# A change to a kernel

A Trainium2 kernel in Tile. Each change is traced through the code before it is run; then its result is given, and at the end why.

## The inputs

From the reference program:

~~~python
D_MODEL = 2048
BATCH = 1
SEQ = 512
DEPTH = 1
DEC_BATCH = 8
DEC_SEQ = 1
PAST_LEN = 4096
PAGE_SIZE = 128
MIX_WIDTH = D_MODEL
DN_WIDTH = MIX_WIDTH // 2
DN_HEADS = 8
DN_HEAD_DIM = DN_WIDTH // DN_HEADS
CONV_W = 4
CHUNK = 64
POOL_WIDTH = MIX_WIDTH - DN_WIDTH
POOL_WINDOWS = (2, 4, 8, 16)
N_POOL_GROUPS = len(POOL_WINDOWS)
POOL_GROUP = POOL_WIDTH // N_POOL_GROUPS
POOL_BUF = max(POOL_WINDOWS) - 1
D_FF = -(-8 * D_MODEL // (3 * 256)) * 256
IN_COLS = 4 * DN_WIDTH + 2 * DN_HEADS + POOL_WIDTH
EPS = 1e-6
kernel_name = "hymba_gdn_pool_decoder_step"
_drawn_inputs = setup_inputs
def setup_inputs(seed: int = 0) -> dict:
    key = jax.random.key(seed)
    ks = jax.random.split(key, 20)
    f32 = jnp.float32
    def nrm(k, shape, scale):
        return jax.random.normal(k, shape, f32) * scale
    x_prompt = nrm(ks[0], (BATCH, SEQ, D_MODEL), 1.0)
    x_sample = nrm(ks[1], (DEC_BATCH, DEC_SEQ, D_MODEL), 1.0)
    state_delta = nrm(ks[2], (DEPTH, DEC_BATCH, DN_HEADS, DN_HEAD_DIM, DN_HEAD_DIM), DN_HEAD_DIM ** -0.5)
    state_conv = nrm(ks[3], (DEPTH, DEC_BATCH, CONV_W - 1, 3 * DN_WIDTH), 1.0)
    state_pool = nrm(ks[4], (DEPTH, DEC_BATCH, POOL_BUF, POOL_WIDTH), 1.0)
    norm_mix = 1.0 + nrm(ks[5], (DEPTH, D_MODEL), 0.02)
    w_in = nrm(ks[6], (DEPTH, D_MODEL, IN_COLS), D_MODEL ** -0.5)
    conv_w = nrm(ks[7], (DEPTH, CONV_W, 3 * DN_WIDTH), CONV_W ** -0.5)
    a_log = jnp.log(jax.random.uniform(ks[8], (DEPTH, DN_HEADS), f32, 1.0, 16.0))
    dt = jnp.exp(jax.random.uniform(ks[9], (DEPTH, DN_HEADS), f32, math.log(1e-3), math.log(1e-1)))
    dt_bias = dt + jnp.log(-jnp.expm1(-dt))
    dn_norm = 1.0 + nrm(ks[10], (DEPTH, DN_HEAD_DIM), 0.02)
    w_pool = nrm(ks[11], (DEPTH, N_POOL_GROUPS, POOL_GROUP, POOL_GROUP), POOL_GROUP ** -0.5)
    pool_scale = 1.0 + nrm(ks[12], (DEPTH, POOL_WIDTH), 0.1)
    w_out = nrm(ks[13], (DEPTH, MIX_WIDTH, D_MODEL), (2 * DEPTH * MIX_WIDTH) ** -0.5)
    norm_ffn = 1.0 + nrm(ks[14], (DEPTH, D_MODEL), 0.02)
    w_gate_up = nrm(ks[15], (DEPTH, D_MODEL, 2 * D_FF), D_MODEL ** -0.5)
    w_down = nrm(ks[16], (DEPTH, D_FF, D_MODEL), (2 * DEPTH * D_FF) ** -0.5)
    norm_final = 1.0 + nrm(ks[17], (D_MODEL,), 0.02)
    return {"x_prompt": x_prompt, "x_sample": x_sample,
            "state_delta": state_delta, "state_conv": state_conv, "state_pool": state_pool,
            "norm_mix": norm_mix, "w_in": w_in, "conv_w": conv_w, "a_log": a_log,
            "dt_bias": dt_bias, "dn_norm": dn_norm, "w_pool": w_pool, "pool_scale": pool_scale,
            "w_out": w_out, "norm_ffn": norm_ffn, "w_gate_up": w_gate_up, "w_down": w_down,
            "norm_final": norm_final}
def setup_inputs(seed=0):
    import zlib
    import numpy as np
    out = dict(_drawn_inputs(seed))
    spreads = {}
    factors = {'dn_norm': 8.0, 'norm_ffn': 5.457, 'norm_final': 2.816}
    for name, (base, spread) in spreads.items():
        noise = np.random.default_rng([zlib.crc32(name.encode()), seed]).standard_normal(out[name].shape)
        drawn = base * np.exp(spread * noise) if base else spread * noise
        out[name] = __import__('jax').numpy.asarray(drawn.astype(out[name].dtype))
    for name, factor in factors.items():
        out[name] = (out[name] * factor).astype(out[name].dtype)
    return out
~~~

## The kernel

This version passes the check below. Parts that the changes do not touch are left out, as marked.

~~~python
from contextlib import ExitStack
import concourse.bass as bass
import concourse.tile as tile
from concourse import mybir
from concourse._compat import with_exitstack
from concourse.masks import make_identity
F32 = mybir.dt.float32
F32R = mybir.dt.float32r
I32 = mybir.dt.int32
AF = mybir.ActivationFunctionType
ALU = mybir.AluOpType
AX = mybir.AxisListType
PSUM = bass.MemoryType.PSUM
DRAM = bass.MemoryType.DRAM
P = 128
# ... lines 16 to 18 left out
SEQ = 512
NTOK = NB + SEQ
H = 8
NCH = 4
# ... lines 23 to 27 left out
HALF = NTOK // 2
FP = FT // 2
SIZES = (7, 7, 8)
HG = 8
BUFS = {
    "ext": 2, "y": 1, "ys": 1, "g3": 3, "junk": 1, "ss": 2, "rr": 2, "nb": 1, "u": 1, "tm": 2, "xt_": 1, "uu": 2,
    "qts": 1, "fq": 2, "aq": 1, "vs": 2, "bt": 2, "tq": 1, "R": 2, "W": 2, "S": 2, "so": 2, "ro": 2, "s0": 2, "s2": 1, "kd": 4, "st": 2,
}
SKEW = 3
# ... lines 37 to 43 stand in the diff
        self.now += 1
        for i, tasks in enumerate(self.tracks):
            self.wait[i] -= 1
            while tasks and self.wait[i] <= 0 and self.now >= tasks[0][1]:
                n = next(tasks[0][0], None)
                if n is None:
                    tasks.pop(0)
                else:
                    self.wait[i] = n
    def finish(self, track):
        while self.tracks[track]:
            self.step()
@with_exitstack
def decoder_kernel(ctx, tc, x_prompt, x_sample, state_delta, state_conv, state_pool, norm_mix, w_in,
# ... lines 58 to 61 left out
    te, act, dve, pool, sp = nc.tensor, nc.scalar, nc.vector, nc.gpsimd, nc.sync
    const = ctx.enter_context(tc.tile_pool(name="const", bufs=1))
    dram = ctx.enter_context(tc.tile_pool(name="dram", bufs=1, space=DRAM))
    ps_mm = ctx.enter_context(tc.tile_pool(name="ps_mm", bufs=3, space=PSUM))
    ps_dn = ctx.enter_context(tc.tile_pool(name="ps_dn", bufs=5, space=PSUM))
    wpl = ctx.enter_context(tc.tile_pool(name="wpl", bufs=3))
    xs_ = ExitStack()
    xpl = xs_.enter_context(tc.tile_pool(name="xpl", bufs=1))
    mpl = ctx.enter_context(tc.tile_pool(name="mpl", bufs=1, side="right"))
    c1s = ExitStack()
    c1 = c1s.enter_context(tc.tile_pool(name="c1", bufs=1, side="right"))
# ... lines 73 to 93 left out
    mixb = mpl.tile([P, 8, NTOK], F32, name="mixb")
    mix = [mixa[:, k, :] for k in range(8)] + [mixb[:, k, :] for k in range(8)]
# ... lines 96 to 100 left out
    weave = Weave()
    def granule(view, k0, n, mcols, parts=None):
# ... lines 103 to 106 left out
        def load(ks=slice(0, n)):
            sp.dma_start(raw[:, :f].rearrange("p (k c) -> p k c", k=n)[:, ks, :], view[:, k0 + ks.start:k0 + ks.stop, :])
        def cut(eng, r=slice(0, f)):
# ... lines 110 to 118 left out
        else:
            parts.append((load, cut))
        return (hi[:, :f].rearrange("p (k c) -> p k c", k=n),
                lo[:, :f].rearrange("p (k c) -> p k c", k=n))
    def weights(view, K, parts=None):
# ... lines 124 to 127 left out
        for n in sizes:
            hi, lo = granule(view, k0, n, P, parts)
            for j in range(n):
                out.append((hi[:, j, :], lo[:, j, :]))
# ... lines 132 to 141 left out
    def product(w, hi, lo, evict, skew=SKEW):
# ... lines 143 to 147 left out
        for i in range(K + skew):
# ... lines 149 to 152 left out
            if i >= skew:
                step(acc, w, hi, lo, 1, i - skew)
                if i < K + skew - 1:
                    weave.step()
        finish(1)
        weave.step()
    def split(hi, lo, src):
        act.copy(hi, src)
        dve.tensor_tensor(lo, src, hi.bitcast(F32), op=ALU.subtract)
    def part(hk, half, k0=0, k1=8):
        return (mixa, mixb)[hk][:, k0:k1, HALF * half:HALF * half + HALF]
    def subtract(dst, a, b):
        n = dst.shape[1]
        for r in (slice(0, n // 2), slice(n // 2, n)):
            dve.tensor_tensor(dst[:, r, :], a[:, r, :], b[:, r, :], op=ALU.subtract)
# ... lines 168 to 172 left out
    def pow_mhalf(out, src):
        n = src.shape[0]
        pool.tensor_tensor(out, src, mhalf[:n, :src.shape[1]], op=ALU.pow)
# ... lines 176 to 192 left out
        return prm[:, 112 + k:113 + k]
    def nfin(k):
        return prm[:, 128 + k:129 + k]
    def pscale(k):
        return prm[:, 144 + k:145 + k]
    dnw = prm[:, 152:153]
    pres = ExitStack()
    pre = pres.enter_context(tc.tile_pool(name="pre", bufs=1))
    ccs = pre.tile([P, NB, 24], F32, name="ccs")
# ... lines 202 to 211 stand in the diff
            normed_out(ccs[:, :, t], acc, 0, NB, 0)
        else:
            normed_out(ext[:, 3 + 256:3 + 512], acc, 264, NTOK, 264)
    with tc.tile_pool(name="ph0", bufs=2) as ph0, tc.high_priority(offset=10 * AHEAD), tc.manual_schedule():
        pr0 = ph0.tile([KT, P], F32, name="pr0", bufs=1)
        pr1 = ph0.tile([112, P], F32, name="pr1", bufs=1)
        pr2 = ph0.tile([32, P], F32, name="pr2", bufs=1)
        wba_raw = ph0.tile([P, KT, 16], F32, name="wba_raw", bufs=1)
        ss0 = ph0.tile([P, 10], F32, name="ss0", bufs=1)
        rs0 = ph0.tile([P, 8], F32, name="rs0", bufs=1)
        sel = ph0.tile([P, NB], F32, name="sel", bufs=1)
        xts = [ph0.tile([P, D if ti else P], F32, name=f"xt{ti}", bufs=1) for ti in range(5)]
        def span(ti):
            return slice(NB + P * (ti - 1), NB + P * ti) if ti else slice(0, NB)
        def square_sums(ti, eng, cols=slice(0, D), j=0):
            src, out = xts[ti][:, cols], ss0[:, 2 * ti + j:2 * ti + j + 1]
            sq = ph0.tile([P, D // 2], mybir.dt.bfloat16, name=f"sq{j}", bufs=1)[:, :src.shape[1]]
            if eng is act:
                act.activation(sq, src, AF.Square, accum_out=out)
            else:
                dve.scalar_tensor_tensor(sq, src, 1.0, src, op0=ALU.mult, op1=ALU.mult, accum_out=out)
# ... lines 233 to 247 left out
        class Block:
            def __init__(self, ci, j):
                self.ci, self.k = ci, 2 * j
                self.cols = slice(NB + 256 * ci, NB + 256 * ci + 256)
                self.raw = (mixa, mixb)[j // 4][:, self.k % 8:self.k % 8 + 2, self.cols]
                self.hi = xh[:, self.k:self.k + 2, self.cols]
                self.lo = xl[:, self.k:self.k + 2, self.cols]
            def turn(self, ts=(0, 1)):
                if 0 in ts:
                    self.pt = pst()
                for kk in range(2):
                    for t in ts:
                        c = 256 * kk + P * t
                        te.transpose(self.pt[:, c:c + P],
                                     xts[1 + 2 * self.ci + t][:, (self.k + kk) * P:(self.k + kk + 1) * P], ident)
# ... lines 263 to 275 left out
        def load_x(ti):
            sp.dma_start(xts[ti], x_prompt[0][P * (ti - 1):P * ti, :])
# ... lines 278 to 281 left out
        hi3, lo3 = (ph0.tile([P, HG * P], F32R, name=f"{x}3", bufs=1) for x in ("hi", "lo"))
# ... lines 283 to 286 left out
        parts[0][0](slice(0, 2))
        load_x(2)
        parts[0][0](slice(2, HG))
# ... lines 290 to 293 left out
        sp.dma_start(raw3.rearrange("p (k c) -> p k c", k=HG), win_view(1024 + P)[:, HG:2 * HG, :])
        sp.dma_start(wba_raw, w_in[0].rearrange("(k p) c -> p k c", p=P)[:, :, 4096:4112])
        sp.dma_start(pr1[96:112, :], norm_ffn[0].rearrange("(t p) -> t p", p=P))
        sp.dma_start(pr1[0:96, :], conv_w[0].rearrange("i (t p) -> (i t) p", p=P))
        sp.dma_start(pr2[0:16, :], norm_final.rearrange("(t p) -> t p", p=P))
        sp.dma_start(pr2[16:24, :], pool_scale[0].rearrange("(t p) -> t p", p=P))
        sp.dma_start(pr2[24:25, :], dn_norm[0:1, :])
        sp.dma_start(adt[:, 0:H], a_log[0:1, :].broadcast_to([P, H]))
        sp.dma_start(adt[:, H:2 * H], dt_bias[0:1, :].broadcast_to([P, H]))
# ... lines 303 to 309 left out
        half = slice(0, D // 2), slice(D // 2, D)
# ... lines 311 to 318 left out
        def spill(kg):
            m, r = (mixa, mixb)[kg // 2], slice(4 * (kg % 2), 4 * (kg % 2) + 4)
# ... lines 321 to 327 left out
        for i in range(4):
            B[i].turn((0,))
        for h in range(2):
            act.copy((mixa, mixb)[h][:, :, 0:NB],
                     ptp[:, P:2 * P].rearrange("p (b k) -> p k b", k=KT)[:, 8 * h:8 * h + 8, :])
        square_sums(0, act, slice(0, P))
        xms = ph0.tile([P, KT, NB], F32, name="xms", bufs=1)
        for h in range(2):
            r = slice(8 * h, 8 * h + 8)
            dve.tensor_tensor(xms[:, r, :], (mixa, mixb)[h][:, :, 0:NB],
                              prm[:, 96 + 8 * h:104 + 8 * h].rearrange("p (k o) -> p k o", o=1)
                              .broadcast_to([P, 8, NB]), op=ALU.mult)
        act.copy(xh[:, :, 0:NB], xms)
        sb = ph0.tile([P, P], F32, name="sb", bufs=1)
# ... lines 342 to 344 left out
        parts[0][1](act, slice(0, 2 * P))
        parts[0][1](dve, slice(0, 2 * P))
        dgs, pbs = {1: diagonal(1)}, {}
        for i in range(4):
            B[i].turn((1,))
# ... lines 350 to 352 left out
        parts[0][1](act, slice(2 * P, HG * P))
        B[0].low()
        for i in range(17):
# ... lines 356 to 367 left out
            if i == 0:
                parts[0][1](dve, slice(2 * P, HG * P))
# ... lines 370 to 380 left out
            if i in (1, 3):
                parts[1][1](dve, slice(2 * P * (i - 1), 2 * P * (i + 1)))
# ... lines 383 to 397 left out
            if i + 4 < 16:
                B[i + 4].turn()
# ... lines 400 to 431 left out
    with ExitStack() as p1:
        p1.enter_context(tc.manual_schedule(engines={mybir.EngineType.PE}))
        gt = p1.enter_context(tc.tile_pool(name="gt", bufs=1))
        d1 = p1.enter_context(tc.tile_pool(name="d1", bufs=1))
        def d1tile(tag, shape, name, dtype=F32):
            return (pre if tag == "ext" else d1).tile(shape, dtype, tag=tag, name=name, bufs=BUFS[tag])
        def scratch(*tags):
            width = {"nb": 1024, "u": 1024}
            tiles = [[d1tile(t, [P, width.get(t, SEQ)], "sc_" + t), 0] for t in tags]
            def take(n):
                for x in tiles:
                    if x[1] + n <= x[0].shape[1]:
# ... lines 444 to 452 left out
        gcr_d = dram.tile([H, SEQ], F32, name="gcr_d")
        def gates():
            take = scratch("aq", "g3")
            bas = d1tile("s0", [32, NTOK], "bas")
            for c0, c1 in CHUNKS:
                pa = pst()[:32, :c1 - c0]
                for k in range(KT):
                    te.matmul(pa, wba[:, k, :], xh[:, k, c0:c1], start=(k == 0), stop=False)
                    te.matmul(pa, wba[:, k, :], xl[:, k, c0:c1], start=False, stop=(k == KT - 1))
                    if k % 8 == 7:
                        yield 1
                normed_out(bas[:, c0:c1], pa, c0, c1, c0)
            yield 2
# ... lines 466 to 470 left out
            with tc.high_priority(offset=AHEAD):
# ... lines 472 to 475 left out
                bt = take(80).rearrange("p (c j) -> p c j", c=5)
                dve.tensor_tensor(bt, bt2[:, :, 0:16], bt2[:, :, 16:32], op=ALU.add)
                al, db = adt[:, 0:H], adt[:, H:2 * H]
                eb = take(5 * H).rearrange("p (c h) -> p c h", c=5)
                dve.tensor_scalar(eb, bt[:, :, 0:8], -80.0, None, op0=ALU.max)
# ... lines 481 to 489 left out
                dve.tensor_tensor(ax, bt[:, :, 8:16], db.rearrange("p (o h) -> p o h", o=1).broadcast_to([P, 5, H]),
# ... lines 491 to 504 left out
                dve.scalar_tensor_tensor(gtok, ax, -1.0, al.rearrange("p (o h) -> p o h", o=1).broadcast_to([P, 5, H]),
                                         op0=ALU.mult, op1=ALU.mult)
            yield 20
# ... lines 508 to 511 left out
            te.matmul(pg[:, 64:96], ones, g4, start=True, stop=True)
            v3 = lambda a: a.rearrange("p (c h) -> p c h", c=NCH)
            dve.tensor_copy(gcs, v3(pg[:, 0:32]))
            act.activation(negc, v3(pg[:, 0:32]), AF.Exp)
            dve.tensor_scalar(negc, negc, -1.0, None, op0=ALU.mult)
            act.activation(edec, v3(pg[:, 32:64]), AF.Exp)
            act.activation(egl, v3(pg[:, 64:96]), AF.Exp)
            pr = pst()
            for c in range(NCH):
# ... lines 521 to 527 stand in the diff
            ds_ = take(2 * H * NB)[:NB].rearrange("p (a b) -> p a b", b=NB)
            dve.tensor_tensor(ds_, es.rearrange("p a (h o) -> p (a h) o", o=1).broadcast_to([NB, 2 * H, NB]),
                              ident[:NB, :NB].rearrange("p (o b) -> p o b", o=1).broadcast_to([NB, 2 * H, NB]),
                              op=ALU.mult)
            yield 4
            pe_ = pst()
            te.matmul(pe_[:, 0:128], ones[:NB, :], ds_.rearrange("p a b -> p (a b)"), start=True, stop=True)
            dve.tensor_copy(sgb.rearrange("p a h b -> p (a h b)"), pe_[:, 0:128])
        scv = gt.tile([P, 24, NB], F32, name="scv")
# ... lines 537 to 543 left out
        def load_rows(rows, tags):
            out = []
            r0 = 0
            for tag in tags:
                n = min(rows.shape[0] - r0, SEQ)
                if n < P:
                    nt = d1tile(tag, [P, P], "nt")
                    pool.dma_start(nt[:n, :], rows[r0:r0 + n, :])
                    out.append((r0, [nt[:n, :]]))
                else:
                    n = n // P * P
                    nt = d1tile(tag, [P, NCH, P], "nt")
                    pool.dma_start(nt[:, :n // P, :], rows[r0:r0 + n, :].rearrange("(j p) c -> p j c", p=P))
                    out.append((r0, [nt[:, j, :] for j in range(n // P)]))
                r0 += n
            return out
        def turned(dst, pieces):
            for r0, tiles in pieces:
                pt = pst()
                n = 0
                for t in tiles:
                    m = t.shape[0]
                    te.transpose(pt[:, n:n + m], t, ident[:m, :m])
                    n += m
                dve.tensor_copy(dst[:, r0:r0 + n], pt[:, :n])
                yield 1
        def states():
            take = scratch("u", "nb")
# ... lines 572 to 574 left out
            yield 10
            yield from turned(sct.rearrange("p b i t -> p (b i t)"), conv_rows)
            tm = take(192).rearrange("p (t b) -> p t b", t=24)
            for i in range(3):
                wv = prm[:, i * 24:(i + 1) * 24].rearrange("p (t o) -> p t o", o=1).broadcast_to([P, 24, NB])
# ... lines 580 to 587 left out
            yield from turned(spf, pool_rows)
# ... lines 589 to 601 left out
            sp.dma_start(nc_sample[0, :, 0:2, :], state_conv[0, :, 1:3, :])
            sp.dma_start(np_sample[0, :, 0:14, :], state_pool[0, :, 1:15, :])
        utfs = []
        for i in range(2):
            ut = gt.tile([P, 2, NCH, P], F32, name=f"utf{i}")
            pool.memset(ut, 0.0)
            utfs.append(ut)
        sck = gt.tile([P, H, 3, NCH], F32, name="sck")
        nd_d = dram.tile([H, 4, NCH, 32, 32], F32, name="nd_d")
        ud_d = dram.tile([H, 4, 2, NCH, 32, 32], F32, name="ud_d")
        def v3(a):
            return a.rearrange("p (c j) -> p c j", c=NCH)
        def bc3(a):
            return a.rearrange("p (c o) -> p c o", o=1).broadcast_to([P, NCH, P])
        def ck(c):
            return slice(P * c, P * (c + 1))
        def qkv_tile(sec, h, out, ext=None):
            t = sec * 8 + h
            if ext is None:
                ext = columns()
                product(weights(win_view(sec * 1024 + h * P), KT), xhk, xlk,
                        lambda ci, c0, c1, acc: to_columns(ext, t, ci, acc))
            y = d1tile("y", [P, SEQ], "y")
            dve.tensor_scalar(y, ext[:, 0:SEQ], cw(0, t), None, op0=ALU.mult)
            for i in range(1, 4):
                dve.scalar_tensor_tensor(y, ext[:, i:i + SEQ], cw(i, t), y, op0=ALU.mult, op1=ALU.add)
            act.activation(out, y, AF.Silu)
            pool.tensor_copy(ccp[:, :, t], ext[:, SEQ:SEQ + 3])
        tok_d = dram.tile([4, H, P, SEQ], F32, name="tok_d")
        def by_chunk(a):
            return a.rearrange("p (i c q) -> p c i q", i=4, c=NCH)
        def by_column(a):
            return a.rearrange("p (i q) -> p i q", i=4)
        def scaled(a, s):
# ... lines 636 to 658 stand in the diff
                                         op0=ALU.subtract, op1=ALU.min)
            act.activation(dm, dm, AF.Exp)
            return gcb, dm
        def squares(src, ss):
            junk = d1tile("junk", [P, P], "junk")
            for c in range(NCH):
                act.activation(junk, src[:, ck(c)], AF.Square, accum_out=ss[:, c:c + 1])
        def keys(h):
            kT, nn = mixb[:, h % 4, 0:SEQ], mixb[:, 4 + h % 4, 0:SEQ]
            _, dm = decay(h)
# ... lines 669 to 671 left out
            ss = d1tile("ss", [P, NCH], "ss")
            junk = d1tile("junk", [P, P], "junk")
            for c in range(NCH):
                dve.scalar_tensor_tensor(junk, gp_[:, ck(c)], 1.0, ident, op0=ALU.mult, op1=ALU.mult,
                                         accum_out=ss[:, c:c + 1])
            dve.tensor_scalar(ss, ss, EPS, None, op0=ALU.add)
            rr = d1tile("rr", [P, NCH], "rr")
            pow_mhalf(rr, ss)
            fk, ik, ad = sck[:, h, 0, :], sck[:, h, 1, :], sck[:, h, 2, :]
            dve.tensor_tensor(fk, rr, rr, op=ALU.mult)
            dve.tensor_tensor(fk, fk, btok[:, 0:4, h], op=ALU.mult)
            dve.tensor_tensor(ik, ss, rr, op=ALU.mult)
            dve.tensor_tensor(ad, fk, edec[:, :, h], op=ALU.mult)
            for c in range(NCH):
                dve.scalar_tensor_tensor(nn[:, ck(c)], gp_[:, ck(c)], fk[:, c:c + 1], dm[:, ck(c)],
                                         op0=ALU.mult, op1=ALU.mult)
            yield 6 if h < 3 else 2
# ... lines 689 to 705 stand in the diff
                w = 32 - t
                tm = d1tile("tm", [64, 256], "tm")
                tv = tm[:, 0:t * w].rearrange("p (s j) -> p s j", j=w)
# ... lines 709 to 718 stand in the diff
            fk, ik = sck[:, h, 0, :], sck[:, h, 1, :]
            utf = utfs[h % 2]
# ... lines 721 to 728 stand in the diff
            xt_ = d1tile("xt_", [P, NCH, 96], "xt_")
            act.copy(xt_, v3(xp)[:, :, 0:96])
            cur = d1tile("uu", [P, SEQ], "uu")
            pool.tensor_copy(v3(cur), udf)
            yield 2
            for it in range(3):
                yp = v3(pst())
                j = slice(32 * it + 32, P)
                for c in range(NCH):
                    te.matmul(yp[0:96, c, j], xt_[:, c, :], udf[:, c, j] if it == 0 else v3(cur)[:, c, j],
                              start=True, stop=True)
                dve.scalar_tensor_tensor(v3(cur)[0:96, :, j], yp[0:96, :, j], -1.0, udf[0:96, :, j],
                                         op0=ALU.mult, op1=ALU.add)
                if it == 0:
                    dve.tensor_tensor(v3(kd), v3(kd), bc3(sck[:, h, 2, :]), op=ALU.mult)
                if it == 2:
                    gq_ = pst()
                    for c in range(NCH):
                        te.matmul(gq_[:, ck(c)], kT[:, ck(c)], qT[:, ck(c)], start=True, stop=True)
                    aq = d1tile("aq", [P, SEQ], "aq")
# ... lines 749 to 754 stand in the diff
            op_ = pst()
            S = None
            for c in range(NCH):
                if S is None:
                    R = by_chunk(vs)[:, c]
                else:
                    kp = pst()
                    te.matmul(kp[:, 0:P], kT[:, ck(c)], S, start=True, stop=True)
                    Rt = d1tile("R", [P, P], "R")
                    dve.scalar_tensor_tensor(by_column(Rt), by_column(kp[:, 0:P]), negc[:, c, h:h + 1],
                                             by_chunk(vs)[:, c], op0=ALU.mult, op1=ALU.add)
                    R = Rt
                    yield 2
# ... lines 768 to 771 left out
                yield 2
                dp = pst()
                te.matmul(dp[:, 0:P], kd[:, ck(c)], W, start=True, stop=True)
                S2 = d1tile("S", [P, P], "S")
                if S is None:
                    dve.tensor_copy(S2, dp[:, 0:P])
                else:
                    dve.scalar_tensor_tensor(S2, S, egl[:, c, h:h + 1], dp[:, 0:P], op0=ALU.mult, op1=ALU.add)
                    te.matmul(op_[:, ck(c)], qts[:, ck(c)], S, start=True, stop=False)
# ... lines 781 to 787 stand in the diff
                        act.activation(by_column(junk), by_chunk(qk)[:, j], AF.Square, accum_out=ss[:, j:j + 1])
                    dve.tensor_scalar(ss, ss, EPS, None, op0=ALU.add)
                    fq = d1tile("fq", [P, NCH], "fq")
                    pow_mhalf(fq, ss)
                    dve.tensor_scalar(fq, fq, float(P) ** -0.5, None, op0=ALU.mult)
            sp.dma_start(nd_prompt[0, 0, h], S)
            so = d1tile("so", [P, NCH], "so")
            squares(op_, so)
            ro = d1tile("ro", [P, NCH], "ro")
            dve.tensor_tensor(ro, fq, fq, op=ALU.mult)
            dve.tensor_tensor(so, so, ro, op=ALU.mult)
            dve.tensor_scalar(so, so, 1.0 / P, EPS, op0=ALU.mult, op1=ALU.add)
            pow_mhalf(ro, so)
# ... lines 801 to 811 stand in the diff
            smp["take"] = take
            ys = take(192).rearrange("p (t b) -> p t b", t=24)
            dve.tensor_tensor(ys, ccs.rearrange("p b t -> p t b"),
                              prm[:, 72:96].rearrange("p (t o) -> p t o", o=1).broadcast_to([P, 24, NB]), op=ALU.mult)
            dve.tensor_tensor(ys, ys, scv, op=ALU.add)
            act.activation(kqs[:, :, :, 1], ys[:, 0:8, :], AF.Silu)
            act.activation(kqs[:, :, :, 0], ys[:, 8:16, :], AF.Silu)
            act.activation(vsm, ys[:, 16:24, :], AF.Silu)
# ... lines 820 to 824 left out
            yield 8
# ... lines 826 to 836 left out
        def sample_product(h):
            pk = pst()
            for hf in range(2):
                s0 = d1tile("uu", [P, 4, P], "s0")
                sp.dma_start(s0, state_delta[0, 4 * hf:4 * hf + 4, h].rearrange("b k v -> k b v"))
                for j in range(4):
                    b = 4 * hf + j
                    te.matmul(pk[:, 2 * b:2 * b + 2], s0[:, j, :], kqs[:, h, b, :], start=True, stop=True)
                    yield 1
            dve.tensor_copy(smp["kq"][:, 16 * h:16 * h + 16], pk[:, 0:16])
        def sample_out():
# ... lines 848 to 864 left out
            yield 4
# ... lines 866 to 877 left out
            sp.dma_start(u_d, ur)
            yield 1
        def conv_out():
            for half in range(2):
# ... lines 882 to 888 left out
                yield 1
# ... lines 890 to 893 left out
            sp.dma_start(nc_prompt[0, 0].rearrange("j (t p) -> (j t) p", p=P), st[:72, :])
# ... lines 895 to 932 left out
        def pool_mix(gi, dh, dl):
            hi, lo = granule(wpv[:, gi], 0, 2, 256)
            yield 1
            for mo in range(2):
                w = [(hi[:, k, mo * P:(mo + 1) * P], lo[:, k, mo * P:(mo + 1) * P]) for k in range(2)]
                m = 8 + 2 * gi + mo
                for ci, (c0, c1) in enumerate(CHUNKS):
                    acc = {ci: pst()[:, :c1 - c0]}
                    for k in range(2):
                        step(acc, w, dh, dl, ci, k)
                    with tc.high_priority(offset=AHEAD):
                        act.activation(mix[m][:, c0:c1], acc[ci], AF.Copy, scale=pscale(m - 8))
                    yield 1
        def pool_out():
# ... lines 947 to 951 left out
                act.dma_start(np_sample[0, b, 14, :].rearrange("(t p) -> t p", p=P), st[8 * b:8 * b + 8, :])
            yield 1
            pt = pst()
            te.transpose(pt[:120, 0:P], pcp.rearrange("p j t -> p (j t)"), ident)
            st = d1tile("st", [P, P], "st")
            dve.tensor_copy(st[:120, :], pt[:120, 0:P])
            sp.dma_start(np_prompt[0, 0].rearrange("j (t p) -> (j t) p", p=P), st[:120, :])
        def qv_tiles(h):
# ... lines 960 to 974 stand in the diff
                qkv_tile(1, h, mixb[:, h % 4, 0:SEQ],
                         {0: ext_first, 1: ext_second}.get(h))
# ... lines 977 to 984 stand in the diff
                z_tile(h)
            for h in range(4 * b, 4 * b + 4):
                qv_tiles(h)
        weave.add(conv_out())
        weave.add(sample_norms())
        for h in range(H):
            weave.add(sample_product(h))
        weave.add(sample_out())
        splits = {}
        def operands(t):
            gi = t // 2
            if gi not in splits:
                tags = ("ext", "ext") if gi == 3 else (("aq", "vs"), ("qts", "xt_"))[gi % 2]
                dh = [d1tile(x, [P, NTOK], "dh", F32R) for x in tags]
                dl = [d1tile("kd", [P, NTOK], "dl", F32R) for _ in range(2)]
                splits[gi] = dh, dl
            return splits[gi][0][t % 2], splits[gi][1][t % 2]
# ... lines 1002 to 1008 stand in the diff
        for k in order[:14]:
            split(xhk[k], xlk[k], mix[k])
        w = weights(w_out[0].rearrange("(k p) c -> p k c", p=P)[:, :, 8 * P:9 * P], KT)
        acc_out = [ps_mm.tile([P, HALF], F32, tag="mm", name="mm") for _ in range(3)]
        def step_out(i, half):
            k = order[i]
            (wh, wl), c = w[k], slice(HALF * half, HALF * half + HALF)
            acc = acc_out[2 if half else k // 8]
# ... lines 1017 to 1020 left out
        for i in range(KT + SKEW):
            if i == 14:
                weave.finish(1)
# ... lines 1024 to 1029 left out
            weave.step()
# ... lines 1031 to 1033 left out
    def stacked(name, bufs=1, side="left"):
        stack = ExitStack()
        return stack, stack.enter_context(tc.tile_pool(name=name, bufs=bufs, side=side, reuse_waits="tile"))
# ... lines 1037 to 1057 left out
    fb = mixb.rearrange("p k c -> p (k c)")
    quarters = mixa[:, 0:4, :].rearrange("p k c -> p (k c)").rearrange("p (q c) -> p q c", q=8)
    rows = [mix[m] for m in (4, 5, 10, 11, 12, 13, 14, 15)]
    def load_raw(src, t=None):
        if t is None:
            t = wpl.tile([P, HG * P], F32, tag="raw", name="raw")
        t = t[:, :src.shape[1] * P]
        sp.dma_start(t.rearrange("p (k c) -> p k c", c=P), src)
        return t
    def cut_raw(raw, pool_=wpl):
        n = raw.shape[1]
# ... lines 1069 to 1073 left out
    def passes(acc, w, form, start=True, stop=True, ks=None):
        (wh, wl), (xf, xg) = w, forms[form]
        for k in ks or range(wh.shape[1]):
            te.matmul(acc, wh[:, k, :], xf[:, k, :], start=start and k == 0, stop=False)
            te.matmul(acc, wh[:, k, :], xg[:, k, :], start=False, stop=False)
            te.matmul(acc, wl[:, k, :], xf[:, k, :], start=False, stop=stop and k == wh.shape[1] - 1)
    class Pair:
# ... lines 1081 to 1086 left out
        def add(self, name):
            r = self.raw
            a, b, dst, op = {"S3": ("A11", "A21", "A21", ALU.subtract), "S2": ("A22", "S3", "A22", ALU.subtract),
                             "S1": ("S2", "A11", "A11", ALU.add), "S4": ("A12", "S2", "A12", ALU.subtract)}[name]
            r[name] = r[dst]
            dve.tensor_tensor(r[name], r[a], r[b], op=op)
        def multiply(self, n):
# ... lines 1094 to 1101 left out
            passes(self.bank[n], self.w[w], form, ks=range(k0, self.w[w][0].shape[1]))
# ... lines 1103 to 1120 left out
        def plain(self, hook):
            w = self.w
            a, (b0, *c) = [pst()[:, :HALF] for _ in range(2)], [pst()[:, :HALF] for _ in range(3)]
# ... lines 1124 to 1144 left out
    class LastPair(Pair):
# ... lines 1146 to 1150 left out
        def add(self, name):
            r = self.raw
            a, b, dst, op = {"S3": ("A11", "A21", "A21", ALU.subtract), "S2": ("A22", "S3", "S3", ALU.subtract),
                             "S1": ("S2", "A11", "A11", ALU.add), "S4": ("A12", "S2", "S2", ALU.subtract)}[name]
            r[name] = r[dst]
            dve.tensor_tensor(r[name], r[a], r[b], op=op)
# ... lines 1157 to 1159 left out
            def add(x, a, b=None):
                dve.tensor_tensor(x, a, x if b is None else b, op=ALU.add)
# ... lines 1162 to 1211 left out
    def gate_out(i, half, a, b):
        c = slice(HALF * half, HALF * half + HALF)
# ... lines 1214 to 1230 left out
    def sample_state(i):
        h, hf = divmod(i, 2)
        bs = slice(4 * hf, 4 * hf + 4)
# ... lines 1234 to 1237 left out
        pool.dma_start(ub.rearrange("p b v -> p (b v)"),
                       u_d[r0:r0 + 4, :].rearrange("(o b) v -> o (b v)", o=1).broadcast_to([P, 4 * P]))
        yield
        kv = kns[:, h, bs].rearrange("p (b o) -> p b o", o=1).broadcast_to([P, 4, P])
        eg = sgb[:, 0, h, bs].rearrange("p (b o) -> p b o", o=1).broadcast_to([P, 4, P])
# ... lines 1243 to 1246 left out
        yield
# ... lines 1248 to 1259 left out
    def diagonals(rv):
        dg = p2a.tile([P, HALF], F32, tag="dg", name="dg", bufs=1)
# ... lines 1262 to 1272 left out
    def normed(hk, half, k0, k1, eng=dve):
        x, rb = part(hk, half, k0, k1), rb2[:, HALF * half:HALF * half + HALF]
        eng.tensor_tensor(x, x, rb.rearrange("p (o c) -> p o c", o=1).broadcast_to([P, k1 - k0, HALF]), op=ALU.mult)
# ... lines 1276 to 1278 left out
    def cut_form(name, src, k0=0, k1=8):
        hi, lo = forms[name]
        cuts = [slice(k, k + 2) for k in range(k0, k1, 2)]
        for r in cuts:
            act.copy(hi[:, r, :], src[:, r, :])
        for r in cuts:
            dve.tensor_tensor(lo[:, r, :], src[:, r, :], hi[:, r, :].bitcast(F32), op=ALU.subtract)
    clock, ready, weigh = [0], [], []
    def out_pair(m0):
        def out(i, half, a, b):
# ... lines 1289 to 1291 left out
            if half:
                ready.append((m0 + i, clock[0]))
        return Pair(lambda i, j: wov[:, 8 * j:8 * j + 8, (m0 + i) * P:(m0 + i + 1) * P], out)
    def squares_out(now=False):
        while ready and (now or ready[0][1] + 1 < clock[0]):
            m, _ = ready.pop(0)
            sq = p2.tile([P, NTOK], F32, tag="sq", name="sq")
            act.activation(sq, mix[m], AF.Square)
            pool.dma_start(h_d[m], mix[m])
            (dve if now else pool).tensor_tensor(sqa, sqa, sq, op=ALU.add)
            weigh.append((m, clock[0] + 3))
        while weigh and (now or weigh[0][1] <= clock[0]):
            m, _ = weigh.pop(0)
# ... lines 1305 to 1310 left out
    sp.dma_start(xr, xs_d[8])
# ... lines 1312 to 1323 left out
    acc9 = [pst()[:, :HALF] for _ in range(3)]
# ... lines 1325 to 1335 left out
    halves = slice(0, HALF), slice(HALF, NTOK)
# ... lines 1337 to 1340 left out
    act.activation(sqa, mix[8], AF.Square)
    pool.dma_start(h_d[8], mix[8])
    weigh.append((8, 0))
# ... lines 1344 to 1352 left out
    ready.append((9, 2))
# ... lines 1354 to 1370 left out
    acc_a, acc_b, acc_c = ([pst()[:, :HALF] for _ in range(2)] for _ in range(3))
# ... lines 1372 to 1378 left out
    def high(name, src, k):
        act.copy(forms[name][0][:, k:k + 2, :], src[:, k:k + 2, :])
    def low(name, src, k):
        hi, lo = forms[name]
        dve.tensor_tensor(lo[:, k:k + 2, :], src[:, k:k + 2, :], hi[:, k:k + 2, :].bitcast(F32), op=ALU.subtract)
    def stream(name, src, make, lag=1):
        for i in range(4 + lag):
            if i < 4:
                make(2 * i)
                high(name, src, 2 * i)
            if i >= lag:
                low(name, src, 2 * (i - lag))
    def minus(dst, a, b):
        def make(k):
            r = slice(k, k + 2)
            dve.tensor_tensor(dst[:, r, :], a[:, r, :], b[:, r, :], op=ALU.subtract)
# ... lines 1395 to 1398 left out
    def finish(i, half, acc):
        c = slice(HALF * half, HALF * half + HALF)
        add_to(i, half, acc)
        sq = p2.tile([P, NTOK], F32, tag="sq", name="sq")[:, c]
        act.activation(sq, mix[KT - 2 + i][:, c], AF.Square)
# ... lines 1404 to 1450 left out
    def two():
        return [pst()[:, :HALF] for _ in range(2)]
    c0 = [ps_mm.tile([P, HALF], F32, tag="mm", name="mm") for _ in range(2)]
    a0 = two()
    halves = slice(0, HALF), slice(HALF, NTOK)
# ... lines 1456 to 1534 left out
    def fetch(name, part_):
        n = SIZES[part_]
        staged[name] = []
        for r in range(0, n, 2):
            k = min(2, n - r)
            if part_ == 0:
                st = rows[len(spare) % len(rows)]
                spare.append(name)
            else:
                st = stage[-1][1].tile([P, NTOK], F32, tag="st", name="st", bufs=7)
# ... lines 1545 to 1547 left out
            staged[name].append((r, st))
    def fill(name, part_):
# ... lines 1550 to 1552 left out
        for r, st in staged.pop(name):
            k = st.shape[1]
# ... lines 1555 to 1557 left out
    def squares(now=False):
        if ready and (now or ready[0][3] < clock[0]):
            m, c0, c1, _ = ready.pop(0)
# ... lines 1561 to 1563 left out
            act.activation(sq[:, c0:c1], x, AF.Square)
            act.activation(x, x, AF.Copy, scale=nfin(m))
            if not first:
                adding.append((sq[:, c0:c1], sq2[:, c0:c1]))
    late = {}
    def add_up(eng=dve, n=9):
        while adding and n:
            n -= 1
            sq, total = adding.pop(0)
            eng.tensor_tensor(total, total, sq, op=ALU.add)
    def down_pair(part_, mp):
# ... lines 1575 to 1579 left out
        def out(i, half, a, b):
# ... lines 1581 to 1583 left out
            if half and part_ == len(SIZES) - 1:
                ready.append((2 * mp + i, 0, NTOK, clock[0]))
        def done(i, half):
# ... lines 1587 to 1589 left out
            m, c = 2 * mp + i, slice(HALF * half, HALF * half + HALF)
            last = half in late
            sq = sql[:, c] if last else wdp.tile([P, HALF], F32, tag="sqh", name="sqh")
            act.activation(sq, mix[m][:, c], AF.Square)
# ... lines 1594 to 1609 left out
    def turn(events, p, r21, part_=0):
        for x in events:
            if x[0] == "+":
                p.load(x[1:], r21 if x == "+A21" else None)
            elif x[0] in "A-":
                p.cut(x.strip("-"))
            elif x[0] == "S":
                p.add(x)
            elif x[0] == "<":
                fetch(x[1:], part_)
            else:
                fill(x, part_)
    def run(pairs, r21, hook=None, order=FIRST, last=None):
        if stage:
            stage.pop()[0].close()
        def during(q, j):
            if hook:
                hook(q, j)
            if last and q == len(pairs) - 1:
                turn(TAIL.get(j, ()), last, r21)
# ... lines 1630 to 1632 left out
        stage.append(stacked("st"))
    def cross(part_, last, done=None, then=None):
# ... lines 1635 to 1637 left out
        last.plain(lambda step: turn(LAST[step], dps[part_][0], r21, part_))
        if done:
            done()
        dps[part_][0].plain(lambda step: turn(HEAD[step], dps[part_][1], r21_, part_))
# ... lines 1642 to 1650 left out
    def tile_(t):
        return slice(NB + P * t, NB + P * t + P)
# ... lines 1653 to 1659 left out
    def roots_of(pn, tiles):
        n = len(tiles)
        sv = wdp.tile([P, 2], F32, tag="sv", name="sv", bufs=3)
        rs = wdp.tile([P, 2], F32, tag="rv", name="rv", bufs=3)
# ... lines 1664 to 1670 left out
    def sample_squares():
        s8 = wdp.tile([P, NB], F32, name="s8")
        pool.tensor_tensor(s8, sq2[:, 0:NB], sql[:, 0:NB], op=ALU.add)
        ss = wdp.tile([P, P], F32, name="sqs")
        pool.tensor_copy(ss.rearrange("p (b k) -> p b k", b=NB),
                         s8.rearrange("p (b o) -> p b o", o=1).broadcast_to([P, NB, KT]))
        return ss
# ... lines 1678 to 1684 left out
    def out_groups(t, kgs):
        for kg in kgs:
# ... lines 1687 to 1698 left out
            if not todo:
                sp.dma_start(y_prompt[0][P * t:P * t + P, 1024 * (kg // 2):1024 * (kg // 2) + 1024], ot)
    def wide_bank():
        return ps_mm.tile([P, 512], F32, tag="mm", name="mm")
    def sample_rows():
        xs = fins[0][1].tile([P, P], F32, name="xs", bufs=1)
        for m in range(2):
            pool.tensor_copy(xs.rearrange("p (b k) -> p k b", b=NB)[:, 8 * m:8 * m + 8, :], (mixa, mixb)[m][:, :, 0:NB])
        return xs
    def sample_out_rows(pt):
        o = fins[0][1].tile([P, P], F32, name="os", bufs=1)
# ... lines 1710 to 1716 left out
    sss, ssp = stacked("ss", 2, "right")
# ... lines 1718 to 1729 left out
    stage.pop()[0].close()
# ... lines 1731 to 1737 left out
    stage.pop()[0].close()
    for x in ("T4", "T3", "T2"):
        fls[x].close()
    fins.append(stacked("fin", 6))
    turn_tokens(3, (2, 3, 1))
    pn = token_sums((0, 1))
    ss = sample_squares()
# ... lines 1745 to 1755 left out
    te.matmul(pt[:, P:P + 2], ss, ones[:, 0:2], start=True, stop=True)
# ... lines 1757 to 1776 left out
def kernel(**inputs):
# ... lines 1778 to 1780 left out
    from concourse import mybir as _mybir
    from concourse.bass_utils import run_bass_kernel_spmd as _run
    nc = _bacc.Bacc("TRN2", target_bir_lowering=False, num_devices=1, dynamic_dma_scratch_size=8192)
    arrays, args = {}, []
    for name in _INS:
        a = _np.ascontiguousarray(inputs[name])
        arrays[f"in_{name}_dram"] = a
        args.append(nc.dram_tensor(f"in_{name}_dram", a.shape, _mybir.dt.from_np(a.dtype), kind="ExternalInput").ap())
    for i, (shape, dtype) in enumerate(_OUTS):
        dt = _mybir.dt.from_np(_np.dtype(dtype))
        args.append(nc.dram_tensor(f"out_{i}_dram", shape, dt, kind="ExternalOutput").ap())
# ... lines 1792 to 1795 left out
~~~

## The check

Each version is built for the chip and then run in the instruction-level simulator with its race detector on. The run must end, and the outputs must be finite and agree with the reference within bounds. A version can fail by a data race, a semaphore race, a deadlock, NaN or inf, wrong values, a read of memory that it has not written, or a refusal by the build. The simulator fills memory that was never written with NaN and refuses most reads of bytes that still belong to an earlier tile. Tile gives a tile its slot at its first write; tiles of one tag take their slots in the order in which the code first writes them, while other ready work may be reordered; a deadlock over slots is found when the kernel is built. The race detector takes semaphore waits and drains, with what follows from them, as order. Queue order serves between TensorE's matmuls and transposes, except in the row-tile case below; on another engine it does not order a compute instruction's write after an earlier compute instruction's read, whatever the distance. It also counts as data races, when nothing orders them, two engines on one PSUM bank and 32-partition quadrant, reads included; two matmuls from different row tiles of one tiling mode into one bank and quadrant; and two Pool instructions in which different Q7 cores both read or both write the same 16 partitions, the cores being counted from each operand's start partition. A wait on an engine's compute instruction covers its earlier compute instructions. Most reads of SBUF or PSUM bytes last written under another tensor's name are refused, padding included.

## Change 1, to the kernel above

~~~diff
--- before.py
+++ after.py
@@ -37,7 +37,7 @@
 AHEAD = 2000
 class Weave:
     def __init__(self):
-        self.tracks, self.wait, self.now = ([], []), [0, 0], 0
+        self.tracks, self.wait, self.now = ([], [], []), [0, 0, 0], 0
     def add(self, task, track=0, delay=0):
         self.tracks[track].append((task, self.now + delay))
     def step(self):
@@ -202,10 +202,12 @@
     rb = pre.tile([P, NTOK], F32, name="rb")
     def normed_out(out, acc, c0, c1, base):
         dve.tensor_tensor(out, acc[:, c0 - base:c1 - base], rb[:out.shape[0], c0:c1], op=ALU.mult)
+    exts = [pre.tile([P, 3 + SEQ], F32, tag="ext", name="ext", bufs=2) for _ in range(2)]
+    for ext in exts:
+        pool.memset(ext[:, 0:3], 0.0)
     def columns():
-        ext = pre.tile([P, 3 + SEQ], F32, tag="ext", name="ext", bufs=2)
-        pool.memset(ext[:, 0:3], 0.0)
-        return ext
+        exts.append(exts.pop(0))
+        return exts[1]
     def to_columns(ext, t, ci, acc):
         if ci == 0:
             normed_out(ext[:, 3:3 + 256], acc, NB, 264, 0)
@@ -521,7 +523,7 @@
                 te.matmul(pr[:H, P * c:P * (c + 1)], gtok[:, c, :], triu, start=True, stop=True)
             gr = d1tile("vs", [H, SEQ], "gr")
             dve.tensor_copy(gr, pr[:H, :])
-            pool.dma_start(gcr_d, gr)
+            sp.dma_start(gcr_d, gr)
             es = take(2 * H)[:NB].rearrange("p (a h) -> p a h", a=2)
             act.activation(es[:, 0, :], gtok[:NB, 4, :], AF.Exp)
             dve.tensor_copy(es[:, 1, :], btok[:NB, 4, :])
@@ -636,23 +638,36 @@
             a = a.rearrange("p (i c q) -> p i c q", i=4, c=NCH)
             dve.tensor_tensor(a, a, s.rearrange("p (o c u) -> p o c u", o=1, u=1).broadcast_to([P, 4, NCH, 32]),
                               op=ALU.mult)
-        def turn_blocks(kind, h, src, dst):
+        def turn(kind, h, src, dst):
             bt, d = d1tile("bt", [P, SEQ], "bt"), tok_d[kind, h]
             if kind % 2:
                 dve.transpose(bt, src)
                 d = d.rearrange("p f -> (p f)").rearrange("(c p f) -> c p f", c=NCH, p=P)
-                sp.dma_start(d.rearrange("c p f -> p c f"), v3(bt))
+                pool.dma_start(d.rearrange("c p f -> p c f"), v3(bt))
                 rows = d.rearrange("c (i p) (j q) -> j p (c i) q", p=32, q=32)
             else:
                 dve.transpose(bt.rearrange("p (j c q) -> p c j q", j=4, c=NCH),
                               src.rearrange("p (c j q) -> p c j q", j=4, c=NCH))
-                sp.dma_start(d, bt)
+                pool.dma_start(d, bt)
                 rows = d.rearrange("(i p) (j f) -> j p i f", p=32, j=4)
+            yield 6
             for j in range(4):
-                sp.dma_start(dst[32 * j:32 * j + 32, :].rearrange("p (n q) -> p n q", n=rows.shape[2]), rows[j])
+                pool.dma_start(dst[32 * j:32 * j + 32, :].rearrange("p (n q) -> p n q", n=rows.shape[2]), rows[j])
+            if kind == 3:
+                yield 7
+                gate(h, dst)
+        def key_rows(h):
+            kds[h] = d1tile("kd", [P, SEQ], "kd")
+            yield from turn(1, h, mixb[:, h % 4, 0:SEQ], kds[h])
+        def cleared(h):
+            nn3 = v3(mixb[:, 4 + h % 4, 0:SEQ])
+            for q in range(4):
+                r = slice(32 * q, 32 * q + 32)
+                pool.memset(nn3[r, :, r], 0.0)
+            yield 1
         def decay(h):
             gcb = d1tile("g3", [P, SEQ], "gcb")
-            pool.dma_start(gcb, gcr_d[h:h + 1, :].broadcast_to([P, SEQ]))
+            sp.dma_start(gcb, gcr_d[h:h + 1, :].broadcast_to([P, SEQ]))
             dm = d1tile("g3", [P, SEQ], "dm")
             for c in range(NCH):
                 dve.scalar_tensor_tensor(dm[:, ck(c)], gcb[:, ck(c)], gcs[:, c, h:h + 1], mneg,
@@ -689,17 +704,15 @@
             nn3 = v3(nn)
             for q in range(4):
                 r = slice(32 * q, 32 * q + 32)
-                pool.dma_start(nd_d[h, q].rearrange("c s j -> s c j"), nn3[r, :, r])
-            for q in range(4):
-                r = slice(32 * q, 32 * q + 32)
-                pool.memset(nn3[r, :, r], 0.0)
+                sp.dma_start(nd_d[h, q].rearrange("c s j -> s c j"), nn3[r, :, r])
+            weave.add(cleared(h), 2, 5)
         def eliminate(b):
             hs = slice(4 * b, 4 * b + 4)
             nb = d1tile("nb", [64, 32, 32], "nb")
-            pool.dma_start(nb.rearrange("p s j -> p (s j)"), nd_d[hs].rearrange("h q c s j -> (h q c) (s j)"))
+            sp.dma_start(nb.rearrange("p s j -> p (s j)"), nd_d[hs].rearrange("h q c s j -> (h q c) (s j)"))
             u = d1tile("u", [64, 32, 32], "u")
             uf = u.rearrange("p s j -> p (s j)")
-            yield 10
+            yield 14
             pool.memset(uf, 0.0)
             pool.memset(uf[:, 0:1024:33], 1.0)
             for t in range(31, 0, -1):
@@ -709,10 +722,10 @@
                 dve.tensor_tensor(tv, nb[:, 0:t, t:t + 1].broadcast_to([64, t, w]),
                                   u[:, t:t + 1, t:32].broadcast_to([64, t, w]), op=ALU.mult)
                 dve.tensor_tensor(u[:, 0:t, t:32], u[:, 0:t, t:32], tv, op=ALU.subtract)
-            pool.dma_start(ud_d[hs, :, 0].rearrange("h q c s j -> (h q) c (s j)"), uf)
+            sp.dma_start(ud_d[hs, :, 0].rearrange("h q c s j -> (h q) c (s j)"), uf)
             ut = d1tile("nb", [64, 32, 32], "ut")
             dve.tensor_copy(ut, u.rearrange("p s j -> p j s"))
-            pool.dma_start(ud_d[hs, :, 1].rearrange("h q c s j -> (h q) c (s j)"), ut.rearrange("p s j -> p (s j)"))
+            sp.dma_start(ud_d[hs, :, 1].rearrange("h q c s j -> (h q) c (s j)"), ut.rearrange("p s j -> p (s j)"))
             yield 1
         def delta(h, qT, qk, vs):
             kT, nn, kd = mixb[:, h % 4, 0:SEQ], mixb[:, 4 + h % 4, 0:SEQ], kds[h]
@@ -721,8 +734,6 @@
             udf, tdf = utf[:, 0], utf[:, 1]
             gcb, dm = decay(h)
             act.activation(gcb, gcb, AF.Exp)
-            qts = d1tile("qts", [P, SEQ], "qts")
-            dve.tensor_tensor(qts, qT, gcb, op=ALU.mult)
             xp = pst()
             for c in range(NCH):
                 te.matmul(xp[:, P * c:P * c + 96], nn[:, ck(c)], tdf[:, c, 0:96], start=True, stop=True)
@@ -749,6 +760,8 @@
                     for c in range(NCH):
                         dve.scalar_tensor_tensor(aq[:, ck(c)], gq_[:, ck(c)], fk[:, c:c + 1], dm[:, ck(c)],
                                                  op0=ALU.mult, op1=ALU.mult)
+                    qts = d1tile("qts", [P, SEQ], "qts")
+                    dve.tensor_tensor(qts, qT, gcb, op=ALU.mult)
                 if it == 1:
                     scaled(vs, ik)
                 yield 2
@@ -781,7 +794,7 @@
                 te.matmul(op_[:, ck(c)], aq[:, ck(c)], W, start=(S is None), stop=True)
                 S = S2
                 yield 1
-                if c == 1:
+                if c == 2:
                     ss = d1tile("ss", [P, NCH], "ss")
                     junk = d1tile("junk", [P, P], "junk")
                     for j in range(NCH):
@@ -801,11 +814,9 @@
             dve.tensor_tensor(ro, ro, fq, op=ALU.mult)
             on = nn
             dve.tensor_tensor(v3(on), v3(op_), bc3(ro), op=ALU.mult)
-            turn_blocks(3, h, on, on)
-            weave.add(gate(h, on), 1, 12)
+            weave.add(turn(3, h, on, on), 2, 3)
         def gate(h, on):
             dve.scalar_tensor_tensor(mix[h][:, NB:NTOK], on, dnw, mix[h][:, NB:NTOK], op0=ALU.mult, op1=ALU.mult)
-            yield 1
         smp = {}
         def sample_norms():
             take = scratch("nb", "u")
@@ -960,15 +971,15 @@
             utf = utfs[h % 2].rearrange("p a c j -> p (a c) j")
             for q in range(4):
                 r = slice(32 * q, 32 * q + 32)
-                pool.dma_start(utf[r, :, r], ud_d[h, q].rearrange("a c s j -> s (a c) j"))
+                sp.dma_start(utf[r, :, r], ud_d[h, q].rearrange("a c s j -> s (a c) j"))
             vs = d1tile("vs", [P, SEQ], "vs")
             qkv_tile(2, h, vs)
-            turn_blocks(2, h, vs, vs)
+            weave.add(turn(2, h, vs, vs), 2, 5)
             qT = d1tile("s0", [P, SEQ], "qT")
             qkv_tile(0, h, qT)
             qk = d1tile("tq", [P, SEQ], "qk")
-            turn_blocks(0, h, qT, qk)
-            weave.add(delta(h, qT, qk, vs), 0, 1)
+            weave.add(turn(0, h, qT, qk), 2, 9 if h % 4 else 17)
+            weave.add(delta(h, qT, qk, vs), 0, 1 if h % 4 else 12)
         kds = {}
         for b in range(2):
             for h in range(4 * b, 4 * b + 4):
@@ -977,8 +988,7 @@
                 if h == 0:
                     weave.add(states())
                     weave.add(gates(), 1)
-                kds[h] = d1tile("kd", [P, SEQ], "kd")
-                turn_blocks(1, h, mixb[:, h % 4, 0:SEQ], kds[h])
+                weave.add(key_rows(h), 2, 5)
                 weave.add(keys(h), 1, 16)
             weave.add(eliminate(b), 1)
             for h in range(4 * b, 4 * b + 4):
@@ -1002,7 +1012,7 @@
         for t in (6, 7, 4, 5, 2, 3, 0, 1):
             pool_tile(t, operands)
             if t % 2:
-                weave.add(pool_mix(t // 2, *splits[t // 2]), 1, 12 if t > 1 else 7)
+                weave.add(pool_mix(t // 2, *splits[t // 2]), 1, 20 if t == 7 else 12 if t > 1 else 7)
         weave.add(pool_out(), 0, 6)
         order = [*range(8), 14, 15, 12, 13, 10, 11, 8, 9]
         subtract(part(0, 1), part(0, 1), part(0, 0))
~~~

### Trace

1. Hunks in order.
 - `Weave` gets a third track with its own wait counter.
 - `columns()` rotates two lasting tiles of tag `ext`. Columns 0:3 are cleared once, by Pool.
 - `gr` to `gcr_d` moves from `pool` to `sp`.
 - `turn_blocks` becomes a generator `turn`. It transposes and stores, does `yield 6`, then issues four loads; kind 3 adds `yield 7` and the gate. Its DMAs go to `pool`.
 - `key_rows` and `cleared` are new. `decay`, `keys`, `eliminate` and `utf` DMAs go to `sp`; `eliminate` waits 14 instead of 10.
 - `qts` is made at `it == 2`, and the sums over `qk` move from `c == 1` to `c == 2`.
 - `qv_tiles` puts `turn(2)`, `turn(0)` on track 2 and `delta` on track 0, with new delays. `pool_mix` of t = 7 waits 20.

2. `exts`: with [A, B], the first call leaves [B, A] and returns `exts[1]` = A; the second returns B; the third A. That alternates like the old two slots. The evictions printed start at column 3 (`ext[:, 3:3 + 256]`, `ext[:, 3 + 256:3 + 512]`), so columns 0:3 keep their zeros. Reuse of A makes a write after reads of the same tile, which Tile tracks. `operands(6)` takes two further `ext` tiles after the last q product. Whether `pool_tile` calls `columns()` after that is in left-out lines.

3. Is the name `turn` a trap? A second `def turn(events, p, r21, part_=0)` rebinds it in the same function, but far below the weave. `turn(...)` generators are made earlier, and `key_rows` calls it when run, also before. `Block.turn` is an attribute. No clash in the printed order.

4. DMAs moved between `pool` and `sp`: plain FP32 copies without transpose or cast, legal on both. DMAs on one queue are not ordered by it, as the Trainium skill says in its DMA page; the order of `tok_d` store and load comes from Tile's waits, since both go through the DRAM tile `tok_d`. Those waits exist only in the order the code emits, so emission order is what must be traced.

5. Weave arithmetic. A `yield n` at step s resumes at s + n. `add` makes a task ready at `now + delay`. Each track is first in, first out, and a step serves track 0, then 1, then 2. One product with K = 16 and skew 3 steps for i = 3..17, which is 15, plus the final `weave.step()`: 16. Lines 149 to 152 are left out; the printed calls give 16.

6. `delta` length: `yield 2`, three times `yield 2`, then c = 0 takes 3 and each later c takes 5. That is 8 + 3 + 15 = 26 steps. The `qk` block at `c == 2` runs 8 + 3 + 5 + 5 = 21 steps after the start. Lines 768 to 771 are unseen; no yield is counted for them.

7. Block b = 0, with step 0 at the start of `qv_tiles(0)`.
 - h = 0: `turn(2,0)` added at 16, ready 21; at 32 `turn(0,0)` ready 49, `delta(0)` ready 44.
 - h = 1: at 48 `turn(2,1)` ready 53; at 64 `turn(0,1)` ready 73, `delta(1)` ready 65.
 - h = 2: at 80 `turn(2,2)` ready 85; at 96 `turn(0,2)` ready 105, `delta(2)` ready 97.
 Track 0: `delta(0)` 44 to 70, `delta(1)` 70 to 96, `delta(2)` from 97.

8. Does `qk` arrive in emission before its read?
 - h = 0: `turn(0,0)` starts at 49, loads at 55; read at 44 + 21 = 65. In order.
 - h = 1: `turn(2,1)` 55 to 61, `turn(0,1)` 73, loads at 79; read at 70 + 21 = 91. In order.
 - `turn(3,0)`, added at 70, stands behind `turn(0,1)`: starts 79, loads 85, gate 92. `turn(2,2)` starts 92, loads 98; `scaled(vs, ik)` of `delta(2)` is at 101. In order.
 - `turn(3,1)` is added inside step 96, when `delta(1)` ends. `turn(0,2)` is added after that step, so it stands behind. `turn(3,1)`: 99, 105, gate at 112. `turn(0,2)` then starts at 112 and its `yield 6` ends at 118.
 - `delta(2)` reads `by_chunk(qk)[:, j]` at 97 + 21 = 118.

9. Both fall in step 118, and `for i, tasks in enumerate(self.tracks)` serves track 0 first. So the four `act.activation(..., by_chunk(qk)[:, j], AF.Square, ...)` of h = 2 are emitted before the `pool.dma_start(dst[32 * j:...])` that first write that `qk`. Tag `tq` has `bufs` 1, so its only slot last held h = 1's data. The read has no producer to wait for, and the later load is ordered after it instead.

10. Other places. `cleared(h)` follows `keys(h)` by at least 5 steps, during the z products, ahead of `delta`'s `nn` matmuls. `eliminate`'s 14 steps fit the four z products if those have 16 steps each; `z_tile` is unseen. `kds[h]` is set by `key_rows` 5 steps after its product if track 2 is free, long before `delta(h)`. The last gate, h = 7, has eight pool tiles' steps to run in before `split(xhk[k], xlk[k], mix[k])`.

11. Weighing. `qts`, moved to `it == 2`, still reads an unchanged `qT`, since `turn(0)` does not write `qT`. The one fault found is the tie at step 118 for h = 2: a read of a `qk` tile that the code has not yet written, in bytes of the previous `tq` tile. It hangs on 16 steps per product and no hidden yield; one extra step per product would put the loads at 121 against a read at 124. On the printed counts the likely result is a refused read of bytes that are unwritten or belong to the earlier tile, met in the first block of heads.

Verdict before the run: it reads memory that it has not written, or goes out of bounds (chance of passing: 36 in 100).

### Result

The version read memory that it had not written, or went out of bounds.

~~~text
RuntimeError: Attempt to read data for sbuf tensor qk_2867 (id: 296) accessed memory that's potentially conflicting with
  - qk_2438 (line 439, id: 244)
~~~

## Trying a fix

Step 9 found it: `qk_2867` is likely head 2's tile, read at step 118 before its loads, and `qk_2438` the previous owner of the one `tq` slot. The read must come after those loads; `c == 3` puts it at 123, still before the next head's, and head 6 likewise.

~~~diff
--- before.py
+++ after.py
@@ -795,5 +795,5 @@
                 S = S2
                 yield 1
-                if c == 2:
+                if c == 3:
                     ss = d1tile("ss", [P, NCH], "ss")
                     junk = d1tile("junk", [P, P], "junk")
~~~

The sums run 26 steps after each start: at 70, 96, 123 and 155. Their loads are emitted at 55, 79, 118 and 145, and the next head's at 79, 118 and 145, so both orders hold; `fq` still precedes its use after the loop. No tile is added. Likely to pass, unless left-out lines shift the counts or the lasting `ext` tiles meet `pool_tile`. Chance of passing: 77 in 100.

The patched version passed the check.

The run confirms that reading `qk` at `c == 3` removes the refusal, without confirming the step counts or the head; the patched version was not run on a chip. The fault is cured by emission order. The order rests on a margin of five steps for head 2, counted without left-out lines. `scaled(vs, ik)` for head 2 has three, also unguarded.

## Why change 1 failed

The rule is the check's: most reads of bytes that still belong to an earlier tile are refused, this one among them. Tile's waits follow the order in which the code emits, so a read emitted before its tile's first write has no producer to wait for.

In the passing kernel `turn_blocks(0, h, qT, qk)` ran directly, before `delta` was added. On a chip the early read would likely take head 1's values: wrong norms (not run).

The trace in hindsight. Steps 8 and 9 decided it, and they hold: a recount gives 70 and 96 for the ends of `delta(0)` and `delta(1)`, 112 for the start of `turn(0, 2)`, and 118 for both loads and read. The counterfactual in step 11, 121 against 124 with one more step per product, also recounts.

The count rested on left-out lines in `product` and in `delta` after `yield 2`. The refusal fits no hidden yield there, without proving it. Step 10 placed `cleared(h)` "during the z products" with the timing of `z_tile` and parts of `gates` unseen. On the printed counts that is false for heads 4 and 5: `keys(4)` and `keys(5)` end during the key products of heads 6 and 7, and their `cleared` tasks run before the z products begin. This does no harm, since they still precede `delta`. The patched version leaves the lines of the `ext` doubt of step 2 as they were and passes, so that doubt came to nothing in the simulator.

To carry over. When direct calls become delayed generators on one first-in, first-out track, run the step counter for several heads, including what finished heads queue ahead, and check that each tile's writer is emitted before its reader, ties resolved by track order.
